# A change to a kernel

A Trainium2 kernel in raw Bass. Each change is traced through the code before it is run; then its result is given, and at the end why.

## The inputs

From the reference program:

~~~python
D_MODEL = 1024
BATCH = 1
SEQ = 1024
DEPTH = 2
DEC_BATCH = 8
DEC_SEQ = 4
PAST_LEN = 256
PAGE_SIZE = 128
N_A_LAYERS = DEPTH // 2
N_B_LAYERS = DEPTH - N_A_LAYERS
D_RNN = D_MODEL
N_RG_BLOCKS = 8
RG_BLOCK = D_RNN // N_RG_BLOCKS
RG_CONV_W = 4
RG_C = 8.0
HEAD_DIM = 64
N_HEADS = D_MODEL // (2 * HEAD_DIM)
D_K = N_HEADS * 2 * HEAD_DIM
D_V = N_HEADS * 2 * HEAD_DIM
ATTN_SCALE = HEAD_DIM ** -0.5
D_FF = 3 * D_MODEL
FFN_CONV_W = 3
N_BUCKETS = 32
MAX_DISTANCE = 128
Q_BLOCK = 128
EPS = 1e-6
NEG_INF = -1e30
kernel_name = 'yoco_rglru_diffattn_step'
~~~

The reference program's inputs, by name, type and shape:

~~~text
x_prompt: float32 [1, 1024, 1024]
x_sample: float32 [8, 4, 1024]
state_rglru_h: float32 [1, 8, 1024]
state_rglru_conv: float32 [1, 8, 3, 1024]
state_ffn_conv: float32 [2, 8, 2, 6144]
cache_k: float32 [20, 128, 8, 2, 64]
cache_v: float32 [20, 128, 8, 128]
page_table: int32 [8, 2]
rel_bias: float32 [32, 8]
norm_mix: float32 [2, 1024]
norm_ffn: float32 [2, 1024]
final_norm: float32 [1024]
rg_w_in: float32 [1, 1024, 2048]
rg_conv_w: float32 [1, 4, 1024]
rg_conv_b: float32 [1, 1024]
rg_w_a: float32 [1, 8, 128, 128]
rg_b_a: float32 [1, 1024]
rg_w_x: float32 [1, 8, 128, 128]
rg_b_x: float32 [1, 1024]
rg_lambda: float32 [1, 1024]
rg_w_out: float32 [1, 1024, 1024]
kv_norm: float32 [1024]
w_kv: float32 [1024, 2048]
attn_w_q: float32 [1, 1024, 1024]
lam_q1: float32 [1, 64]
lam_k1: float32 [1, 64]
lam_q2: float32 [1, 64]
lam_k2: float32 [1, 64]
attn_subln: float32 [1, 128]
attn_w_o: float32 [1, 1024, 1024]
ffn_w_up: float32 [2, 1024, 6144]
ffn_conv_w: float32 [2, 3, 6144]
ffn_conv_b: float32 [2, 6144]
ffn_w_down: float32 [2, 3072, 1024]
~~~

## The kernel

This version passes the check below. Parts that the changes do not touch are left out, as marked.

~~~python
from contextlib import ExitStack
import numpy as np
import concourse.bass as bass
from concourse import mybir
P = 128
D = 1024
KT = D // P
SEQ = 1024
NB, NS = 8, 4
TS = NB * NS
T = SEQ + TS
NCH = 3
CH = T // NCH
# ... lines 14 to 17 left out
NH = 8
# ... lines 19 to 32 left out
U_A = U_F0 + F_UNITS
U_O = U_A + 3 * NH
U_F1 = U_O + KT
NU = U_F1 + F_UNITS
A_RG = 0
A_OUT = A_RG + 4 * KT
A_F0 = A_OUT + KT
F_ACCS = 12 * GROUPS
A_A = A_F0 + F_ACCS
A_O = A_A + 2
A_F1 = A_O + KT
# ... lines 44 to 57 left out
def accs_after():
# ... lines 59 to 72 left out
    out += [A_O + o + 1 for o in range(KT)]
# ... lines 74 to 91 left out
SCOLS = TS + PAST
TILES = (0, 7, 1, 6, 2, 5, 3, 4)
STEPS = NH * 8
LEAD = 16
RATE = 9
PRODUCTS = (3 * NH - 2) * NCH * KT
# ... lines 98 to 101 left out
def filled(g):
    return min(LEAD + RATE * (g + 1), PRODUCTS)
def chunks_by(g, more):
    return min(LEAD + RATE * g + more, PRODUCTS) // KT
def ring_order():
    order = []
    for g in range(STEPS + 3):
        h, t = divmod(g, 8)
        if 2 <= g < STEPS + 2:
            order += [("w", g - 2, b) for b in range(halves(g - 2))]
        if g < STEPS and t == 2:
            order += [("v", h, 0), ("v", h, 1), ("v", h, 2)]
        if g < STEPS and t in (0, 2, 4):
            order.append((("scores", "weights", "output")[t // 2], h))
        if g < STEPS and t == 5:
            order.append(("turned", h))
        if g >= 3:
# ... lines 119 to 125 stand in the diff
def program(nc, I, O, S):
    F32, F32R, I32 = mybir.dt.float32, mybir.dt.float32r, mybir.dt.int32
    ALU, ACT = mybir.AluOpType, mybir.ActivationFunctionType
    X_AXIS = mybir.AxisListType.X
    with ExitStack() as ctx:
        top = [(nc.sbuf_base + 63) // 64 * 64]
        def at(name, shape, dt, offset):
# ... lines 133 to 139 left out
        X = sb("x", [P, KT, T])
# ... lines 141 to 143 left out
        XNH = sb("xn_hi", [P, KT, T], F32R)
        XNL = sb("xn_lo", [P, KT, T], F32R)
# ... lines 146 to 148 left out
        WHI = sb("w_hi", [P, 2, KT, P], F32R)
        WLO = sb("w_lo", [P, 2, KT, P], F32R)
# ... lines 151 to 153 left out
        IDENT = sb("ident", [P, P])
        EPSC = sb("eps", [P, 1])
        CARRY = sb("carriers", [P, 11])
# ... lines 157 to 162 left out
        SUBG = sb("subln_scaled", [P, 1])
# ... lines 164 to 186 left out
        TAB = at("bias_table", [BUCKETS + 1, NH], F32, a0 + 2048)
        HOT = at("one_hot", [BUCKETS + 1, LINE], F32, a0 + 4096)
        BLN = at("bias_line", [NH, LINE], F32, a0 + 4096 + 4 * LINE)
        HHI = at("h_hi", [P, 4, T], F32R, a0)
        HLO = at("h_lo", [P, 4, T], F32R, a0 + 16 * T)
# ... lines 192 to 209 left out
        V = [yr(f"v{p}", [P, KT, P]) for p in range(2)]
# ... lines 211 to 213 left out
        WTS = [zr(f"w_t{p}", [P, 512 + 512 * p]) for p in range(2)]
# ... lines 215 to 229 left out
        SOUT = fr("sample_out", [P, SBB, P])
# ... lines 231 to 237 left out
        PS = ctx.enter_context(nc.psum_tensor("psum", [P, 8, 512], F32))
        def sem(name):
            return ctx.enter_context(nc.semaphore(name))
        w_in = [sem("w_in0"), sem("w_in1")]
        w_hi, w_lo = sem("w_hi"), sem("w_lo")
        g_in = [sem("g_in0"), sem("g_in1")]
        g_hi, g_lo = sem("g_hi"), sem("g_lo")
        acc_done = sem("acc_done")
        acc_free = [sem("acc_free0"), sem("acc_free1")]
        sq_done, sum_done, sum_mm, root_done = (
            sem(n) for n in ("sq_done", "sum_done", "sum_mm", "root_done"))
        nhi_done, nlo_done, xn_free, yt_done = (
            sem(n) for n in ("nhi_done", "nlo_done", "xn_free", "yt_done"))
        x_in = [sem(f"x_in{k}") for k in range(KT)]
        c_in, lam_in, tab_in, rst_in, fst_in = (
            sem(n) for n in ("c_in", "lam_in", "tab_in", "rst_in", "fst_in"))
        pool_const, act_const, dve_const, scal_done = (
            sem(n) for n in ("pool_const", "act_const", "dve_const", "scal_done"))
        line_mm, line_read, row_out, line_out = (
            sem(n) for n in ("line_mm", "line_read", "row_out", "line_out"))
        rec_state, rec_tap, rec_used, xc_ready, xch_ready, xcl_ready, gel_ready, s_ready, sqrt_ready, h_done, y_done = (
            sem(n) for n in ("rec_state", "rec_tap", "rec_used", "xc_ready", "xch_ready", "xcl_ready",
                             "gel_ready", "s_ready", "sqrt_ready", "h_done", "y_done"))
        FS = [{n: sem(f"{n}{i}") for n in ("u_state", "u_used", "tap_done", "vc_ready", "gc_ready", "gg_ready",
                                           "hf_ready", "hh_ready", "hl_ready", "tail_out")}
              for i in range(2)]
        x_out, x_back = sem("x_out"), sem("x_back")
        w_gain = sem("w_gain")
        chunk_done, raw_done = sem("chunk_done"), sem("raw_done")
        qkh_done, qkl_done = sem("qkh_done"), sem("qkl_done")
        q_zero, qs_done, ks_done = sem("q_zero"), sem("qs_done"), sem("ks_done")
        kv_out = [sem("kv_out0"), sem("kv_out1")]
        ev_done, ev_free = sem("ev_done"), [sem("ev_free0"), sem("ev_free1")]
        bias_in = [sem("bias_in0"), sem("bias_in1")]
        s_done, ttr_done, e_done, wc_done = (
# ... lines 273 to 284 stand in the diff
        block = ctx.enter_context(nc.Block())
        def col(c, n=None):
            return COL[:, c:c + 1] if n is None else COL[:, bass.ds(n + c, 1)]
        XCS = (Z[0], XC1)
        def as_acc(line):
            return line.rearrange("p (c t) -> p c t", c=NCH)
        def acc(a):
            s = a % 2
            return PS[:, 3 * s:3 * s + 3, 0:CH]
# ... lines 294 to 302 left out
        def wait_acc(eng, a, i=None, m=0):
            eng.wait_ge(acc_done, val(a + 1, i, m))
# ... lines 305 to 309 left out
        def bank(e):
            return 6 + EV[e] % 2
        def wait_event(eng, *e):
            eng.wait_ge(ev_done, EV[e] + 1)
        def wait_event_read(eng, *e):
            eng.wait_ge(ev_free[EV[e] % 2], EV[e] // 2 + 1)
# ... lines 316 to 318 left out
        def wait_raw(eng, n):
            if n < 2:
                wait_read(eng, A_A + n)
            else:
                eng.wait_ge(raw_done, 3 * (n - 1))
# ... lines 324 to 333 left out
        def _(sp):
            def load_weights(s, u):
                sp.dma_start(WRAW[:, s], I["w"][bass.ds(u, 1)].rearrange("u p k f -> p (u k) f")
                             ).then_inc(w_in[s], 16)
            def pairs(lo, hi):
                for u in range(lo, hi):
                    sp.wait_ge(w_lo, u - 1)
                    load_weights(u % 2, u)
            def load_gates(n):
                if n >= 2:
                    sp.wait_ge(g_lo, n - 1)
                sp.dma_start(GRAW[:, n % 2], I["gates"][n]).then_inc(g_in[n % 2], 16)
            load_weights(0, 0)
            sp.dma_start(COL[:, :], I["columns"]).then_inc(c_in, 16)
# ... lines 348 to 356 left out
            def strip(h):
                line = S["line"][h:h + 1, P - 1:P - 1 + P * (LINE - 1)]
                sp.dma_start(BIAS[:, h % 2], line.rearrange("h (p m) -> p (h m)", m=LINE - 1)[:, 0:SEQ]
                             ).then_inc(bias_in[h % 2], 16)
            def sample_bias(h):
                for r in range(NS):
                    off = REL0 - PAST - r
                    sp.dma_start(SBI[r:P:NS, TS:SCOLS + NS],
                                 S["row"][h:h + 1, off:off + NKEY].to_broadcast([P // NS, NKEY])
                                 ).then_inc(sb_in, 16)
            def key_pages(h):
                for c in range(NB * NPG):
                    sp.dma_start(KC[:, c], I["cache_k"][bass.ds(page[c], 1), :, h:h + 1, :].rearrange(
                        "n d h s -> d (n h s)")).then_inc(kc_in, 16)
            def value_pages(h):
                for c in range(NB * NPG):
                    sp.dma_start(VC[:, c], I["cache_v"][bass.ds(page[c], 1), :, h:h + 1, :].rearrange(
                        "n s h e -> s (n h e)")).then_inc(vc_in, 16)
            pairs(U_A, U_A + 2)
            sp.wait_ge(line_out, 16)
# ... lines 377 to 379 left out
            sp.dma_start(PT[:, :], I["page_table"]).then_inc(pages_in, 16)
            sp.dma_start(SMK[:, :], I["sample_rows"]).then_inc(mask_in, 16)
            pairs(U_A + 2, U_A + 4)
            sp.wait_ge(pages_in, 16)
            page = [sp.value_load(PT[0:1, c:c + 1], min_val=0, max_val=NPOOL - 1)
                    for c in range(NB * NPG)]
            sp.wait_ge(x_out, 16)
# ... lines 387 to 389 left out
            for h in range(NH):
# ... lines 391 to 393 left out
                if h + 1 < NH:
                    wait_event(sp, "scores", h)
                    key_pages(h + 1)
                    wait_event_read(sp, "scores", h)
                    sample_bias(h + 1)
                if 3 * h + 7 < 3 * NH:
                    pairs(U_A + 3 * h + 7, U_A + 3 * h + 8)
                if h + 1 < NH:
                    wait_event(sp, "output", h)
                    value_pages(h + 1)
                if 0 < h < NH - 1:
                    sp.wait_ge(ttr_done, 16 * h)
# ... lines 406 to 419 stand in the diff
                sp.dma_start(O["y"][:, k, :], Y[:, k, :]).then_inc(y_out, 16)
            sp.wait_ge(y_out, 16 * KT)
            sp.wait_ge(rg_out, 32)
            for s in range(2):
                sp.wait_ge(kv_out[s], outs_by(3 * NH - 2 + s))
                sp.wait_ge(FS[s]["tail_out"], 16)
        @block.gpsimd
        def _(pool):
# ... lines 428 to 433 left out
            def split(u, used, i=None, m=0, stride=0):
                s = u % 2
                if used:
                    pool.wait_ge(acc_done, val(used, i, stride))
                pool.wait_ge(w_in[s], val(16 * (u // 2 + 1), i, 8 * m))
                pool.tensor_scalar(WHI[:, s], WRAW[:, s], 1.0, 0.0, ALU.mult, ALU.add
                                   ).then_inc(w_hi, 1)
                pool.wait_ge(w_hi, val(u + 1, i, m))
                pool.tensor_tensor(WLO[:, s], WRAW[:, s], WHI[:, s].bitcast(F32), ALU.subtract
                                   ).then_inc(w_lo, 1)
# ... lines 444 to 459 left out
            def gates(n):
                if n >= 2:
                    pool.wait_ge(acc_done, acc_diag(n - 2) + 2)
# ... lines 463 to 479 left out
            def split_scaled(n):
                u = U_A + n
                s = u % 2
                if n < 4:
                    pool.wait_ge(acc_done, AFTER[u - 2])
                else:
                    pool.wait_ge(chunk_done, 3 * (n - 3))
# ... lines 487 to 492 left out
                pool.tensor_scalar(WHI[:, s], WRAW[:, s], 1.0, 0.0, ALU.mult, ALU.add
                                   ).then_inc(w_hi, 1)
                pool.wait_ge(w_hi, u + 1)
                pool.tensor_tensor(WLO[:, s], WRAW[:, s], WHI[:, s].bitcast(F32), ALU.subtract
                                   ).then_inc(w_lo, 1)
# ... lines 498 to 515 left out
            for j in range(2):
                pool.wait_ge(chunk_done, 3 * (3 * NH + j - 3))
                split(U_O + j, 0)
            turns(U_O + 2, 2, KT // 2 - 1)
            ffn(U_F1)
        @block.tensor
        def _(pe):
            def product(s, k, a, hi, lo, start, stop, whi=WHI, wlo=WLO):
                for w, r, first, final in ((whi, hi, True, False), (wlo, hi, False, False),
                                           (whi, lo, False, True)):
                    for c in range(NCH):
                        last = pe.matmul(PS[:, 3 * (a % 2) + c, 0:CH], w[:, s, k, :],
                                         r[:, c * CH:(c + 1) * CH],
                                         start=start and first, stop=stop and final)
                return last
            def unit(u, a, i=None, m=0, stride=0, lows=None, release=False):
                pe.wait_ge(w_lo, val(u + 1, i, m))
                wait_room(pe, a, i, stride)
                for k in range(KT):
                    if lows is not None:
                        pe.wait_ge(nlo_done, lows + k + 1)
                    last = product(u % 2, k, a, XNH[:, k, :], XNL[:, k, :], k == 0, k == KT - 1)
                    if release and k < KT - 1:
                        last.then_inc(xn_free, 1)
                last.then_inc(acc_done, 1)
# ... lines 541 to 549 left out
            def bias_line():
                pe.wait_ge(tab_in, 32)
                pe.wait_ge(dve_const, 1)
                for c in range(2):
                    last = pe.matmul(PS[0:NH, 6 + c, :], TAB[:, :], HOT[:, c * 512:(c + 1) * 512],
                                     start=True, stop=True)
                last.then_inc(line_mm, 1)
                pe.wait_ge(line_read, 1)
            def diag(n):
                pe.wait_ge(g_lo, n + 1)
                pe.wait_ge(xcl_ready, n + 1)
                for g in range(2):
                    a = acc_diag(n) + g
                    wait_room(pe, a)
                    product(n % 2, g, a, XCH[:, :], XCL[:, :], True, True, GHI, GLO
                            ).then_inc(acc_done, 1)
            pe.wait_ge(pool_const, 4)
            for k in range(KT):
                pe.wait_ge(nlo_done, k + 1)
                for j in range(2):
                    if k == 0:
                        pe.wait_ge(w_lo, j + 1)
                    last = product(j, k, acc_rec(j), XNH[:, k, :], XNL[:, k, :], k == 0, k == KT - 1)
                    if k == KT - 1:
                        last.then_inc(acc_done, 1)
# ... lines 575 to 584 left out
            for k in range(KT):
                pe.wait_ge(nlo_done, KT + k + 1)
                for j in range(2):
                    if k == 0:
                        pe.wait_ge(w_lo, U_OUT + j + 1)
                        wait_room(pe, A_OUT + j)
                    last = product(j, k, A_OUT + j, XNH[:, k, :], XNL[:, k, :], k == 0, k == KT - 1)
                    if k == KT - 1:
                        last.then_inc(acc_done, 1)
# ... lines 594 to 598 left out
            def ffn(l, u0, a0, lows, norm):
# ... lines 600 to 604 left out
                def down(u, a, g, i=None):
                    pe.wait_ge(FS[l]["hl_ready"], val(2 * g + 2, i, 4))
                    for o in range(KT):
                        s = (u + o // 4) % 2
                        if o % 4 == 0:
                            pe.wait_ge(w_lo, val(u + o // 4 + 1, i, 12))
                        wait_room(pe, a + o, i, 24)
                        for t in range(2):
                            h = 2 * (g % 2) + t
                            last = product(s, 2 * (o % 4) + t, a + o, HHI[:, h, :], HLO[:, h, :],
                                           t == 0, t == 1)
                        last.then_inc(acc_done, 1)
# ... lines 617 to 631 left out
            def fill(n):
                for j in range(pos[0], min(pos[0] + n, PRODUCTS)):
                    q, k = divmod(j, KT)
                    m, c = divmod(q, NCH)
                    if j == 0:
                        wait_read(pe, A_A)
                    if q >= 2 and k == 0:
                        pe.wait_ge(raw_done, q - 1)
                    if c == 0 and k == 0:
                        pe.wait_ge(w_lo, U_A + 2 + m + 1)
                    s, cols = (U_A + m) % 2, slice(c * CH, (c + 1) * CH)
                    pe.matmul(PS[:, q % 2, 0:CH], WHI[:, s, k, :], XNH[:, k, cols],
                              start=(k == 0), stop=False)
                    pe.matmul(PS[:, q % 2, 0:CH], WLO[:, s, k, :], XNH[:, k, cols],
                              start=False, stop=False)
                    last = pe.matmul(PS[:, q % 2, 0:CH], WHI[:, s, k, :], XNL[:, k, cols],
                                     start=False, stop=(k == KT - 1))
                    if k == KT - 1:
                        last.then_inc(chunk_done, 1)
                pos[0] = min(pos[0] + n, PRODUCTS)
            def open_event(*e):
                if EV[e] >= 2:
                    pe.wait_ge(ev_free[EV[e] % 2], EV[e] // 2)
                return bank(e)
            def scores(g):
# ... lines 657 to 661 left out
                if g:
                    pe.wait_ge(ttr_done, 2 * g)
                for b in range(0, n, 512):
                    w = min(512, n - b)
                    for j, (q, k) in enumerate(((QHI, KHI), (QLO, KHI), (QHI, KLO))):
                        for c in range(2):
                            rows = slice(c * HD, (c + 1) * HD)
                            last = pe.matmul(PS[:, 2 + 2 * c + b // 512, 0:w],
                                             q[p][rows, i * P:(i + 1) * P], k[p][rows, b:b + w],
                                             start=(j == 0), stop=(j == 2))
                            if j == 2 and b + w == n:
                                last.then_inc(s_done, 1)
            def turn_weights(g):
                pe.wait_ge(wc_done, g + 1)
                for half in range(halves(g)):
                    z = open_event("w", g, half)
                    for b in range(4 * half, min(4 * half + 4, tile_of(g) + 1)):
                        last = pe.transpose(PS[:, z, (b % 4) * P:(b % 4 + 1) * P],
                                            PR0[g % 4][:, b * P:(b + 1) * P], IDENT[:, :])
                    last.then_inc(ev_done, 1)
            def values(g):
                i, p = tile_of(g), g // 8 % 2
                wait_weights_read(pe, g)
                if g % 8 == 0:
                    wait_event_read(pe, "v", g // 8, 1)
                z = open_event("o", g)
                for b in range(i + 1):
                    last = pe.matmul(PS[:, z, 0:P], WTS[g % 2][:, b * P:(b + 1) * P], V[p][:, b, :],
                                     start=(b == 0), stop=(b == i))
                last.then_inc(ev_done, 1)
            def turn_values(h):
                n = 3 * h + 2
                wait_raw(pe, n)
                for half in range(2):
                    z = open_event("v", h, half)
                    for b in range(4):
                        j = 4 * half + b
                        last = pe.transpose(PS[:, z, b * P:(b + 1) * P],
                                            RAW[n % 2][:, j * P:(j + 1) * P], IDENT[:, :])
                    last.then_inc(ev_done, 1)
                z = open_event("v", h, 2)
                pe.transpose(PS[0:TS, z, 0:P], RAW[n % 2][:, SEQ:T], IDENT[:, :]).then_inc(ev_done, 1)
            def sample_scores(h):
# ... lines 705 to 713 left out
                for bb in range(SBB):
                    for j in range(SG):
                        b = SG * bb + j
                        last = pe.matmul(PS[32 * j:32 * (j + 1), z, TS:SCOLS],
# ... lines 718 to 720 left out
                last.then_inc(ev_done, 1)
            def sample_weights(h):
# ... lines 723 to 725 left out
                for g in range(NPG):
                    last = pe.transpose(PS[:, z, (g + 1) * P:(g + 2) * P],
                                        SPR[:, TS + g * P:TS + (g + 1) * P], IDENT[:, :])
                last.then_inc(ev_done, 1)
            def sample_output(h):
# ... lines 731 to 733 left out
                z = open_event("output", h)
                for bb in range(SBB):
                    for g in range(NPG + 1):
                        for j in range(SG):
                            w = SW[:, g, :] if g < NPG else SWN[:, :]
                            v = VC[:, NPG * (SG * bb + j) + g, :] if g < NPG else VS[:, :]
                            last = pe.matmul(PS[32 * j:32 * (j + 1), z, P * bb:P * (bb + 1)], w, v,
                                             start=(g == 0), stop=(g == NPG))
                last.then_inc(ev_done, 1)
            def sample_turn(h):
                wait_event_read(pe, "output", h)
                z = open_event("turned", h)
                for bb in range(SBB):
                    last = pe.transpose(PS[:, z, P * bb:P * (bb + 1)], SOUT[:, bb, :], IDENT[:, :])
                last.then_inc(ev_done, 1)
            def turn_output(h, half):
                pe.wait_ge(on_done, h + 1)
                z = open_event("ot", h, half)
                for b in range(4):
# ... lines 753 to 767 stand in the diff
                scores(g)
                fill(RATE // 3)
                if g >= 2:
                    turn_weights(g - 2)
                if t == 2:
                    turn_values(h)
                fill(RATE // 3)
# ... lines 775 to 777 left out
                    sample_weights(h)
                if t == 4:
                    sample_output(h)
                if t == 5:
                    sample_turn(h)
                if g >= 3:
                    values(g - 3)
# ... lines 785 to 808 stand in the diff
            wait_event_read(pe, "ot", NH - 1, 1)
            ffn(1, U_F1, A_F1, 5 * KT, 3)
            wait_read(pe, A_F1 + F_ACCS - 1)
            norm_sum(4)
        @block.scalar
        def _(act):
            step = Steps(act, act_step)
            def square(r, k):
                if k >= 2:
                    act.wait_ge(sum_done, KT * r + k - 1)
                act.activation(Z[k % 2][:, 0:T], X[:, k, :], ACT.Square).then_inc(sq_done, 1)
            def high(gain, k):
                act.activation(XNH[:, k, :], X[:, k, :], ACT.Copy, scale=col(gain + k)
                               ).then_inc(nhi_done, 1)
            def root(r):
                act.wait_ge(sum_mm, 2 * r + 1)
                act.activation(RINV[:, 0:SEQ].rearrange("p (b t) -> p b t", b=2), PS[:, 6:8, :],
                               ACT.Sqrt, bias=EPSC[:, :], scale=1.0 / D).then_inc(root_done, 1)
                act.wait_ge(sum_mm, 2 * r + 2)
                act.activation(RINV[:, SEQ:T], PS[:, 6, 0:TS], ACT.Sqrt, bias=EPSC[:, :],
                               scale=1.0 / D).then_inc(root_done, 1)
# ... lines 830 to 841 left out
            for k in range(KT):
                act.dma_start(X[:, k, :], I["x"][:, k, :]).then_inc(x_in[k], 16)
# ... lines 844 to 849 left out
            def bias_line():
                act.wait_ge(line_mm, 1)
                act.activation(BLN[:, 0:SEQ].rearrange("h (c n) -> h c n", c=2), PS[0:NH, 6:8, :],
                               ACT.Copy, scale=-1.0).then_inc(line_read, 1)
                act.wait_ge(line_read, 1)
                act.wait_ge(dve_const, 3)
                act.dma_start(S["row"], BLN[:, :]).then_inc(row_out, 16)
# ... lines 857 to 863 left out
            act.activation(SPT[:, 1], SPT[:, 0], ACT.Exp, scale=-1.0).then_inc(act_const, 1)
# ... lines 865 to 870 left out
            def tap(n):
                act.wait_ge(rec_used, n + 1)
                act.activation(samples(Z[4], RW - 1)[:, :, 0:RW - 1], RST[:, n], ACT.Copy
# ... lines 874 to 877 left out
                act.activation(Z[6][:, 0:m], Z[4][:, 0:m], ACT.Identity, scale=col(C_RGW + n),
                               bias=col(C_RGB + n)).then_inc(rec_tap, 1)
            def xc_high(n):
# ... lines 881 to 883 left out
                act.activation(XCH[:, :], XCS[n % 2][:, 0:T], ACT.Copy).then_inc(xch_ready, 1)
# ... lines 885 to 888 left out
            def recurrence(n):
# ... lines 890 to 892 left out
                act.activation(as_acc(Z[6][:, 0:T]), acc(acc_diag(n)), ACT.Tanh, scale=0.5,
# ... lines 894 to 896 left out
                act.activation(as_acc(Z[1][:, 0:T]), acc(acc_diag(n) + 1), ACT.Tanh, scale=0.5,
                               bias=HBX[:, n:n + 1]).then_inc(acc_free[(acc_diag(n) + 1) % 2], 1)
                wait_read(act, acc_diag(n))
                act.activation(Z[2][:, 0:T], Z[6][:, 0:T], ACT.Tanh, scale=SP2[:, n:n + 1],
                               bias=SP2[:, n:n + 1]).then_inc(s_ready, 1)
                act.activation(Z[3][:, 0:T], Z[6][:, 0:T], ACT.Exp, scale=SPM[:, n:n + 1],
# ... lines 903 to 905 left out
            def y_high(k):
                act.wait_ge(y_done, k + 1)
                act.wait_ge(xn_free, k + 1) if k < KT - 1 else wait_acc(act, acc_gate(KT - 1))
                act.activation(XNH[:, k, :], Y[:, k, :], ACT.Copy).then_inc(nhi_done, 1)
# ... lines 910 to 926 left out
            act.dma_start(S["line"].rearrange("h (p i) -> p h i", p=P),
                          S["row"].unsqueeze(0).to_broadcast([P, NH, LINE])).then_inc(line_out, 16)
            act.dma_start(O["rg_conv"], RTAIL[:, :, :, :]).then_inc(rg_out, 16)
            act.dma_start(O["rg_h"], HTAIL[:, :, :]).then_inc(rg_out, 16)
            def ffn(l, a0):
                q = FS[l]
                TMP = (Z[6], Z[3])
                def up(g, i=None):
                    for t in range(2):
                        f = 2 * g + t
                        for v in range(2):
# ... lines 938 to 943 left out
                            act.activation(samples(Z[4 + v], FW - 1)[:, :, 0:FW - 1], src, ACT.Copy
# ... lines 945 to 954 left out
                            act.activation(TMP[v][:, 0:m], Z[4 + v][:, 0:m], ACT.Identity,
                                           scale=w0, bias=wb).then_inc(q["tap_done"], 1)
# ... lines 957 to 962 left out
                        act.activation(HHI[:, f % 4, :], Z[2][:, 0:T], ACT.Copy
# ... lines 964 to 975 left out
            for k in range(KT):
                wait_read(act, down_acc(A_F0, GROUPS - 1, k))
                act.activation(XNH[:, k, :], X[:, k, :], ACT.Copy).then_inc(nhi_done, 1)
# ... lines 979 to 981 left out
            act.dma_start(S["x"], X[:, :, :]).then_inc(x_out, 16)
            def high_qk(n):
                h, k = divmod(n, 3)
                wait_raw(act, n)
                if h >= 2:
                    act.wait_ge(s_done, 16 * (h - 1))
                elif h == 0:
                    act.wait_ge(x_out, 16)
                act.activation((QHI, KHI)[k][h % 2][:, :], RAW[n % 2][:, 0:SEQ], ACT.Copy
                               ).then_inc(qkh_done, 1)
            def sample_queries(h):
# ... lines 993 to 996 left out
                for c in range(2):
                    q = slice(c * HD, (c + 1) * HD)
                    for bb in range(SBB):
                        o = bb * (P + NS) + 8 * c
                        new = RAW[3 * h % 2][q, SEQ + bb * SG * NS:SEQ + (bb + 1) * SG * NS]
                        last = act.activation(
                            QP[q, o:o + P].rearrange("p (j y) -> p j y", j=SG)[:, :, 0:NS],
                            new.rearrange("p (j s) -> p j s", j=SG), ACT.Copy)
                last.then_inc(qs_done, 1)
            def keys_out(h):
# ... lines 1007 to 1010 left out
                act.activation(KS[:, :], RAW[n % 2][:, SEQ:T], ACT.Copy).then_inc(ks_done, 1)
            def values_out(h):
# ... lines 1013 to 1015 left out
                for half in range(2):
                    wait_event(act, "v", h, half)
                    act.activation(V[h % 2][:, 4 * half:4 * half + 4, :].rearrange("p t e -> p (t e)"),
                                   PS[:, bank(("v", h, half)), :], ACT.Copy
                                   ).then_inc(ev_free[EV["v", h, half] % 2], 1)
                wait_event(act, "v", h, 2)
                if h:
                    wait_event(act, "output", h - 1)
                act.activation(VS[0:TS, :], PS[0:TS, bank(("v", h, 2)), 0:P], ACT.Copy
                               ).then_inc(ev_free[EV["v", h, 2] % 2], 1)
            def weights_back(g):
# ... lines 1027 to 1029 left out
                for half in range(halves(g)):
                    e = ("w", g, half)
                    wait_event(act, *e)
                    lo, hi = 512 * half, min(n, 512 * half + 512)
                    act.activation(WTS[g % 2][:, lo:hi], PS[:, bank(e), 0:hi - lo], ACT.Copy
                                   ).then_inc(ev_free[EV[e] % 2], 1)
            def exponentials(g):
                h, i = g // 8, tile_of(g)
                for c in range(2):
                    act.wait_ge(ttr_done, 2 * g + c + 1)
                    pr = PR[c][g % (4 - 2 * c)][:, 0:(i + 1) * P]
                    act.activation(pr, pr, ACT.Exp, scale=-1.0, bias=MX[:, g % 4, c:c + 1],
# ... lines 1042 to 1049 left out
            def deviation(h):
                act.wait_ge(var_done, h + 1)
                act.activation(SM[:, 2], SM[:, 1], ACT.Sqrt, scale=1.0 / P).then_inc(std_done, 1)
            def output_back(h, half):
                e = ("ot", h, half)
                if h and half == 0:
                    act.wait_ge(o_out, 16 * h)
                wait_event(act, *e)
                act.activation(OTB[:, 512 * half:512 * (half + 1)], PS[:, bank(e), :], ACT.Copy,
                               scale=SUBG[:, :]).then_inc(ev_free[EV[e] % 2], 1)
                if half == 1:
# ... lines 1061 to 1066 stand in the diff
                               accum_out=SST[:, 1:2]).then_inc(sexp_done, 1)
            def sample_second(h):
                e = ("weights", h)
                wait_event(act, *e)
                if h:
                    act.wait_ge(sw_done, 2 * h)
                for g in range(NPG + 1):
                    rows = TS if g == 0 else P
                    out = SCN[:, :] if g == 0 else SC1[:, g - 1, :]
                    act.activation(out.rearrange("p (j r) -> p j r", j=SG),
                                   PS[0:rows, bank(e), g * P:(g + 1) * P].rearrange(
                                       "p (j r) -> p j r", j=SG)[:, :, 8:16], ACT.Copy
                                   ).then_inc(sc1_done, 1)
            def sample_back(h):
                e = ("output", h)
# ... lines 1082 to 1084 left out
                act.activation(SOUT[:, :, :].rearrange("p b e -> p (b e)"), PS[:, bank(e), 0:SBB * P],
                               ACT.Copy).then_inc(ev_free[EV[e] % 2], 1)
            def high_o(h):
                act.wait_ge(o_back[h], 16)
                act.activation(XNH[:, h, 0:SEQ], XNL[:, h, 0:SEQ].bitcast(F32), ACT.Copy
                               ).then_inc(nhi_done, 1)
            high_qk(0)
            sample_queries(0)
            high_qk(1)
# ... lines 1094 to 1101 stand in the diff
                    sample_second(h)
                if t == 5:
                    sample_back(h)
                if g >= 2:
                    weights_back(g - 2)
                if t == 2:
                    values_out(h)
                exponentials(g)
# ... lines 1110 to 1116 left out
                    high_qk(3 * h + 3)
                    sample_queries(h + 1)
                if t == 6 and h + 1 < NH:
                    high_qk(3 * h + 4)
                    keys_out(h + 1)
                if g >= STEPS - 6:
                    high_o(g - (STEPS - 6))
# ... lines 1124 to 1130 stand in the diff
            act.activation(OSQ[:, :, :].rearrange("p h t -> p (h t)"),
                           PS[:, bank(("squares",)), 0:NH * TS], ACT.Sqrt,
                           scale=1.0 / P, bias=EPSC[:, :]).then_inc(ev_free[EV["squares",] % 2], 1)
            weights_back(STEPS - 1)
# ... lines 1135 to 1149 stand in the diff
            ffn(1, A_F1)
            for k in range(KT):
                wait_read(act, down_acc(A_F1, GROUPS - 1, k))
                square(4, k)
            root(4)
        @block.vector
        def _(dve):
            step = Steps(dve, dve_step)
            MUL, ADD, SUB = ALU.mult, ALU.add, ALU.subtract
# ... lines 1159 to 1172 left out
            def evac_line(a, line, hist, i=None, m=0):
                wait_acc(dve, a, i, m)
                b = 3 * (a % 2)
                c2, left = 2 * CH, SEQ - 2 * CH
                dve.tensor_tensor(line[:, hist:hist + c2].rearrange("p (c t) -> p c t", c=2),
                                  PS[:, b:b + 2, 0:CH],
# ... lines 1179 to 1181 left out
                dve.tensor_tensor(samples(line, hist)[:, :, hist:hist + NS],
                                  PS[:, b + 2, left:CH].rearrange("p (b s) -> p b s", b=NB),
# ... lines 1184 to 1197 left out
            def low(m, gain, k):
                dve.wait_ge(nhi_done, KT * m + k + 1)
                dve.scalar_tensor_tensor(XNL[:, k, :], X[:, k, :], col(gain + k),
                                         XNH[:, k, :].bitcast(F32), MUL, SUB).then_inc(nlo_done, 1)
# ... lines 1202 to 1204 left out
            def low_plain(done, k):
                dve.wait_ge(nhi_done, done + k + 1)
                dve.tensor_tensor(XNL[:, k, :], X[:, k, :], XNH[:, k, :].bitcast(F32), SUB
                                  ).then_inc(nlo_done, 1)
            def add_to_x(a, k, i=None, m=0, tm=0):
                wait_acc(dve, a, i, m)
                x = X[:, k, :] if not tm else tile(X, k, i, tm)
# ... lines 1212 to 1215 left out
            dve.memset(CARRY[:, 0:1], 1.0).then_inc(dve_const, 1)
# ... lines 1217 to 1227 left out
            dve.tensor_scalar(SUBG[:, :], col(C_SUB), 1.0 - LAM_INIT, None, MUL)
# ... lines 1229 to 1242 left out
            step(dve.tensor_tensor(NLAM[:, 2:3], NLAM[:, 1:2], NLAM[:, 0:1], SUB))
            step(dve.tensor_scalar(NLAM[:, 3:4], NLAM[:, 2:3], LAM_INIT, None, SUB))
# ... lines 1245 to 1258 left out
            def xc_low(n):
                dve.wait_ge(xch_ready, n + 1)
                dve.tensor_tensor(XCL[:, :], XCS[n % 2][:, 0:T], XCH[:, :].bitcast(F32), SUB
# ... lines 1262 to 1291 left out
            def y_low(k):
                dve.wait_ge(nhi_done, KT + k + 1)
                dve.tensor_tensor(XNL[:, k, :], Y[:, k, :], XNH[:, k, :].bitcast(F32), SUB
                                  ).then_inc(nlo_done, 1)
# ... lines 1296 to 1332 left out
            def ffn(l, a0):
# ... lines 1334 to 1372 left out
                def low_h(f, i):
                    dve.wait_ge(q["hh_ready"], val(f + 1, i, 4))
                    dve.wait_ge(q["hf_ready"], val(f + 1, i, 4))
                    dve.tensor_tensor(HLO[:, f % 4, :], Z[2][:, 0:T], HHI[:, f % 4, :].bitcast(F32),
                                      SUB).then_inc(q["hl_ready"], 1)
# ... lines 1378 to 1439 left out
            def evac_chunks(upto):
                for q in range(taken[0], upto):
                    m, c = divmod(q, NCH)
                    n = m + 2
                    cols = slice(c * CH, (c + 1) * CH)
                    if c == 0:
                        line_free(n)
                    dve.wait_ge(chunk_done, q + 1)
                    if n % 3 == 0:
                        dve.scalar_tensor_tensor(RAW[n % 2][:, cols], PS[:, q % 2, 0:CH], -HD ** -0.5,
                                                 RINV[:, cols], MUL, MUL).then_inc(raw_done, 1)
                    else:
                        dve.tensor_tensor(RAW[n % 2][:, cols], PS[:, q % 2, 0:CH], RINV[:, cols], MUL
                                          ).then_inc(raw_done, 1)
                taken[0] = max(taken[0], upto)
            def output_rows(g):
                h, i = g // 8, tile_of(g)
                wait_event(dve, "o", g)
                if g >= 16 and g % 8 == 0:
                    wait_event(dve, "ot", h - 2, 1)
                e = EV["o", g]
                dve.tensor_copy(OQ[:, h % 2, i, :], PS[:, 6 + e % 2, 0:P]).then_inc(ev_free[e % 2], 1)
            def biased(g):
# ... lines 1463 to 1470 left out
                for c in range(2):
                    dve.wait_ge(s_done, 2 * g + c + 1)
                    dve.memset(CARRY[:, 1 + c:2 + c], 0.0)
                    dve.tensor_tensor_reduce(
# ... lines 1475 to 1477 left out
                        MX[:, g % 4, c:c + 1]).then_inc(ttr_done, 1)
# ... lines 1479 to 1509 left out
            def sample_biased(h):
                e = EV["scores", h]
# ... lines 1512 to 1515 left out
                dve.memset(CARRY[:, 3:4], 0.0)
                dve.tensor_tensor_reduce(SPR[:, :], PS[:, 6 + e % 2, 0:SCOLS], SBI[:, 0:SCOLS],
                                         1.0, 3e38, ADD, ALU.min, SST[:, 0:1]
                                         ).then_inc(ev_free[e % 2], 1)
# ... lines 1520 to 1524 left out
            def sample_combined(h):
                e = EV["weights", h]
                z = 6 + e % 2
                dve.wait_ge(sc1_done, 3 * h + 3)
                if h:
                    wait_event(dve, "output", h - 1)
# ... lines 1531 to 1542 left out
                dve.memset(CARRY[:, 4:5], 0.0).then_inc(ev_free[e % 2], 1)
            def sample_rows(h):
                e = EV["turned", h]
                wait_event(dve, "turned", h)
                for bb in range(SBB):
                    o = bb * (P + NS)
                    last = dve.tensor_copy(
                        OSM[:, h, bb * SG * NS:(bb + 1) * SG * NS].rearrange("p (j s) -> p j s", j=SG),
                        PS[:, 6 + e % 2, o:o + SG * 40].rearrange("p (j x) -> p j x", j=SG)[:, :, 0:NS])
                last.then_inc(ev_free[e % 2], 1)
            def low_o(h):
# ... lines 1554 to 1561 stand in the diff
                    sample_biased(h)
                if t == 3:
                    sample_combined(h)
                if t == 6:
                    sample_rows(h)
                biased(g)
                evac_chunks(chunks_by(g, RATE // 3))
                if g:
# ... lines 1570 to 1573 left out
                    sample_normalized(h)
                if h and t == 4:
                    variance(h - 1)
                if h and t == 5:
                    scaled(h - 1)
                if g == STEPS - 2:
                    wait_event_read(dve, "turned", NH - 1)
                    dve.memset(CARRY[:, 5:6], 0.0).then_inc(osm_done, 1)
# ... lines 1582 to 1587 stand in the diff
            wait_event_read(dve, "squares")
            step(dve.reciprocal(OSQ[:, :, :], OSQ[:, :, :]))
            dve.tensor_tensor(OSM[:, :, :], OSM[:, :, :], OSQ[:, :, :], MUL).then_inc(son_done, 1)
# ... lines 1591 to 1611 stand in the diff
            for k in range(KT):
                add_to_x(down_acc(A_F1, GROUPS - 1, k), k)
                add_square(4, k)
            inverse(4)
            for k in range(KT):
                dve.scalar_tensor_tensor(Y[:, k, :], X[:, k, :], col(C_GOUT + k), RINV[:, :],
                                         MUL, MUL).then_inc(yt_done, 1)
_OUTPUTS = {
# ... lines 1620 to 1655 left out
def kernel(x_prompt, x_sample, state_rglru_h, state_rglru_conv, state_ffn_conv, cache_k, cache_v,
# ... lines 1657 to 1674 left out
    def cols(*vectors):
        return np.concatenate([_tiles(v) for v in vectors], 1)
    columns = cols(
# ... lines 1678 to 1705 left out
    S = {k: nc.dram_tensor(f"scratch_{k}", s, dt.float32, kind="Internal").ap()
         for k, s in {"x": (P, KT, T), "row": (NH, LINE), "line": (NH, P * LINE),
                       "o": (P, NH, SEQ)}.items()}
    program(nc, I, O, S)
# ... lines 1710 to 1723 left out
~~~

## The check

Each version is built for the chip and then run in the instruction-level simulator with its race detector on. The run must end, and the outputs must be finite and agree with the reference within bounds. A version can fail by a data race, a semaphore race, a deadlock, NaN or inf, wrong values, a read of memory that it has not written, or a refusal by the build. The simulator fills memory that was never written with NaN and refuses most reads of bytes that still belong to an earlier tile.

## Change 1, to the kernel above

~~~diff
--- before.py
+++ after.py
@@ -119,7 +119,7 @@
             order.append(("o", g - 3))
         if g < STEPS and h and t >= 6:
             order.append(("ot", h - 1, t - 6))
-        if g == STEPS:
+        if g == STEPS - 1:
             order.append(("squares",))
     return order + [("ot", NH - 1, 0), ("ot", NH - 1, 1)]
 EV = {e: n for n, e in enumerate(ring_order())}
@@ -273,12 +273,12 @@
             sem(n) for n in ("s_done", "ttr_done", "e_done", "wc_done"))
         osq_done, var_done, std_done, on_done = (
             sem(n) for n in ("osq_done", "var_done", "std_done", "on_done"))
-        o_out, o_back = sem("o_out"), [sem(f"o_back{h}") for h in range(NH - 1)]
+        o_out, o_back = sem("o_out"), [sem(f"o_back{h}") for h in range(NH - 2)]
         pages_in, kc_in, vc_in, sb_in = (sem(n) for n in ("pages_in", "kc_in", "vc_in", "sb_in"))
         mask_in, sb_ready, sexp_done, spn_done, sc1_done, sw_done = (
             sem(n) for n in ("mask_in", "sb_ready", "sexp_done", "spn_done", "sc1_done", "sw_done"))
-        osm_done, sosq_done, sostd_done, son_done, osh_done, osl_done = (
-            sem(n) for n in ("osm_done", "sosq_done", "sostd_done", "son_done", "osh_done", "osl_done"))
+        osm_done, sosq_done, son_done, osh_done, osl_done, oth_done = (
+            sem(n) for n in ("osm_done", "sosq_done", "son_done", "osh_done", "osl_done", "oth_done"))
         rg_out = sem("rg_out")
         y_out = sem("y_out")
         dve_step, act_step = sem("dve_step"), sem("act_step")
@@ -406,14 +406,13 @@
                     strip(h + 1)
             pairs(U_O, U_O + 2)
             sp.wait_ge(chunk_done, PRODUCTS // KT)
-            for h in range(NH - 1):
+            for h in range(NH - 2):
                 sp.wait_ge(o_out, 16 * (h + 1))
                 sp.dma_start(XNL[:, h, 0:SEQ].bitcast(F32), S["o"][:, h, :]).then_inc(o_back[h], 16)
-                if h == NH - 3:
-                    wait_event(sp, "output", NH - 1)
-                    sp.wait_ge(s_done, 16 * (NH - 1))
-                    sp.wait_ge(x_out, 16)
-                    sp.dma_start(X[:, :, :], S["x"]).then_inc(x_back, 16)
+            wait_event(sp, "output", NH - 1)
+            sp.wait_ge(s_done, 16 * (NH - 1))
+            sp.wait_ge(x_out, 16)
+            sp.dma_start(X[:, :, :], S["x"]).then_inc(x_back, 16)
             pairs(U_O + 2, NU)
             for k in range(KT):
                 sp.wait_ge(yt_done, k + 1)
@@ -753,15 +752,21 @@
                     last = pe.transpose(PS[:, z, b * P:(b + 1) * P], OQ[:, h % 2, 4 * half + b, :],
                                         IDENT[:, :])
                 last.then_inc(ev_done, 1)
-            def project(ks):
-                for k in ks:
-                    pe.wait_ge(nlo_done, 4 * KT + k + 1)
-                    for j in range(2):
-                        if k == 0:
-                            pe.wait_ge(w_lo, U_O + j + 1)
-                        last = product(j, k, A_O + j, XNH[:, k, :], XNL[:, k, :], k == 0, k == KT - 1)
-                        if k == KT - 1:
-                            last.then_inc(acc_done, 1)
+            def project(k, j, chunks):
+                pe.wait_ge(nlo_done, 4 * KT + k + 1)
+                if k == 0:
+                    pe.wait_ge(w_lo, U_O + j + 1)
+                for c in chunks:
+                    cols = slice(c * CH, (c + 1) * CH)
+                    z = 3 * j + c
+                    pe.matmul(PS[:, z, 0:CH], WHI[:, j, k, :], XNH[:, k, cols],
+                              start=(k == 0), stop=False)
+                    pe.matmul(PS[:, z, 0:CH], WLO[:, j, k, :], XNH[:, k, cols],
+                              start=False, stop=False)
+                    last = pe.matmul(PS[:, z, 0:CH], WHI[:, j, k, :], XNL[:, k, cols],
+                                     start=False, stop=(k == KT - 1))
+                if k == KT - 1:
+                    last.then_inc(acc_done, 1)
             fill(LEAD)
             for g in range(STEPS):
                 h, t = divmod(g, 8)
@@ -785,24 +790,34 @@
                 fill(RATE - 2 * (RATE // 3))
                 if h and t >= 6:
                     turn_output(h - 1, t - 6)
-            turn_weights(STEPS - 2)
-            values(STEPS - 3)
+                if g == STEPS - 5:
+                    pe.wait_ge(raw_done, PRODUCTS // KT)
+                if g >= STEPS - 5:
+                    project(g - (STEPS - 5), 0, (0, 1))
             pe.wait_ge(sosq_done, 1)
             z = open_event("squares")
             pe.matmul(PS[:, z, 0:NH * TS], ONES[:, :], OSQ[:, :, :].rearrange("p h t -> p (h t)"),
                       start=True, stop=True).then_inc(ev_done, 1)
+            project(5, 0, (0, 1))
+            pe.wait_ge(ttr_done, 2 * STEPS)
+            turn_weights(STEPS - 2)
+            values(STEPS - 3)
+            for k in range(3):
+                project(k, 1, (0, 1))
             turn_weights(STEPS - 1)
-            pe.wait_ge(raw_done, PRODUCTS // KT)
-            pe.wait_ge(ttr_done, 2 * STEPS)
+            values(STEPS - 2)
+            for k in range(3, 6):
+                project(k, 1, (0, 1))
+            values(STEPS - 1)
             pe.wait_ge(osl_done, 1)
-            project(range(0, 2))
-            values(STEPS - 2)
-            project(range(2, 4))
-            values(STEPS - 1)
-            project(range(4, NH - 1))
+            for k in range(6):
+                for j in range(2):
+                    project(k, j, (2,))
             turn_output(NH - 1, 0)
             turn_output(NH - 1, 1)
-            project((NH - 1,))
+            for k in range(6, NH):
+                for j in range(2):
+                    project(k, j, range(NCH))
             for s in range(2, KT):
                 unit(U_O + s, A_O + s, release=(s == KT - 1))
             wait_event_read(pe, "ot", NH - 1, 0)
@@ -1061,6 +1076,11 @@
                     wait_event_read(act, "ot", h, 0)
                     wait_event_read(act, "ot", h, 1)
                     act.dma_start(S["o"][:, h, :], OTB[:, :]).then_inc(o_out, 16)
+            def output_high(h, half):
+                e = ("ot", h, half)
+                wait_event(act, *e)
+                act.activation(XNH[:, h, 512 * half:512 * (half + 1)], PS[:, bank(e), :], ACT.Copy,
+                               scale=SUBG[:, :]).then_inc(nhi_done if half else oth_done, 1)
             def sample_exponentials(h):
                 wait_event_read(act, "scores", h)
                 act.activation(SPR[:, :], SPR[:, :], ACT.Exp, scale=-1.0, bias=SST[:, 0:1],
@@ -1094,8 +1114,11 @@
             keys_out(0)
             for g in range(STEPS):
                 h, t = divmod(g, 8)
-                if h and t == 7:
+                if 0 < h < NH - 1 and t == 7:
                     output_back(h - 1, 0)
+                if g == STEPS - 1:
+                    act.wait_ge(chunk_done, PRODUCTS // KT)
+                    output_high(NH - 2, 0)
                 if h > 1 and t == 0:
                     output_back(h - 2, 1)
                 if t == 3:
@@ -1124,7 +1147,7 @@
                 if g == STEPS - 2:
                     act.wait_ge(osm_done, 1)
                     act.activation(OSQ[:, :, :], OSM[:, :, :], ACT.Square).then_inc(sosq_done, 1)
-            output_back(NH - 2, 1)
+            output_high(NH - 2, 1)
             weights_back(STEPS - 2)
             square_sum(STEPS - 4)
             wait_event(act, "squares")
@@ -1135,15 +1158,11 @@
             act.wait_ge(son_done, 1)
             act.activation(XNH[:, :, SEQ:T], OSM[:, :, :], ACT.Copy, scale=SUBG[:, :]
                            ).then_inc(osh_done, 1)
-            high_o(NH - 2)
             for g in range(STEPS - 3, STEPS):
                 square_sum(g)
             deviation(NH - 1)
             for half in range(2):
-                e = ("ot", NH - 1, half)
-                wait_event(act, *e)
-                act.activation(XNH[:, NH - 1, 512 * half:512 * (half + 1)], PS[:, bank(e), :], ACT.Copy,
-                               scale=SUBG[:, :]).then_inc(nhi_done if half else osh_done, 1)
+                output_high(NH - 1, half)
             act.dma_start(FST[:, :, :, :], I["ffn_state"][1]).then_inc(fst_in, 16)
             norm_after_units(3, A_O, C_GFFN1, KT - 1)
             act.wait_ge(fst_in, 32)
@@ -1554,8 +1573,21 @@
                 dve.wait_ge(nhi_done, 4 * KT + h + 1)
                 dve.tensor_tensor(XNL[:, h, 0:SEQ], XNL[:, h, 0:SEQ].bitcast(F32),
                                   XNH[:, h, 0:SEQ].bitcast(F32), SUB).then_inc(nlo_done, 1)
+            def output_low(h, half):
+                e = EV["ot", h, half]
+                cols = slice(512 * half, 512 * (half + 1))
+                dve.wait_ge(*((nhi_done, 4 * KT + h + 1) if half else (oth_done, h - NH + 3)))
+                dve.scalar_tensor_tensor(XNL[:, h, cols], PS[:, 6 + e % 2, :], SUBG[:, :],
+                                         XNH[:, h, cols].bitcast(F32), MUL, SUB
+                                         ).then_inc(ev_free[e % 2], 1)
+                if half:
+                    wait_event_read(dve, "ot", h, 0)
+                    wait_event_read(dve, "ot", h, 1)
+                    dve.memset(CARRY[:, 6 + h - (NH - 2):7 + h - (NH - 2)], 0.0).then_inc(nlo_done, 1)
             for g in range(STEPS):
                 h, t = divmod(g, 8)
+                if g == STEPS - 1:
+                    output_low(NH - 2, 0)
                 if g >= 4:
                     output_rows(g - 4)
                 if t == 1:
@@ -1582,6 +1614,7 @@
                 evac_chunks(chunks_by(g, 2 * (RATE // 3)))
                 if g >= STEPS - 6:
                     low_o(g - (STEPS - 6))
+            output_low(NH - 2, 1)
             output_rows(STEPS - 4)
             combine(STEPS - 1)
             output_rows(STEPS - 3)
@@ -1591,21 +1624,12 @@
             dve.wait_ge(osh_done, 1)
             dve.scalar_tensor_tensor(XNL[:, :, SEQ:T], OSM[:, :, :], SUBG[:, :],
                                      XNH[:, :, SEQ:T].bitcast(F32), MUL, SUB).then_inc(osl_done, 1)
-            low_o(NH - 2)
             output_rows(STEPS - 2)
             output_rows(STEPS - 1)
             variance(NH - 1)
             scaled(NH - 1)
             for half in range(2):
-                e = EV["ot", NH - 1, half]
-                cols = slice(512 * half, 512 * (half + 1))
-                dve.wait_ge(*((nhi_done, 4 * KT + NH) if half else (osh_done, 2)))
-                dve.scalar_tensor_tensor(XNL[:, NH - 1, cols], PS[:, 6 + e % 2, :], SUBG[:, :],
-                                         XNH[:, NH - 1, cols].bitcast(F32), MUL, SUB
-                                         ).then_inc(ev_free[e % 2], 1)
-            dve.wait_ge(ev_free[EV["ot", NH - 1, 0] % 2], EV["ot", NH - 1, 0] // 2 + 1)
-            dve.wait_ge(ev_free[EV["ot", NH - 1, 1] % 2], EV["ot", NH - 1, 1] // 2 + 1)
-            dve.memset(CARRY[:, 6:7], 0.0).then_inc(nlo_done, 1)
+                output_low(NH - 1, half)
             dve.wait_ge(x_back, 16)
             norm_after_units(3, A_O, 5, C_GFFN1)
             ffn(1, A_F1)
~~~

### Trace

1. Hunks in order.
 - `ring_order`: `("squares",)` is appended at g == STEPS-1 = 63 instead of 64.
 - Semaphores: `o_back` shrinks from 7 to 6, `sostd_done` goes and `oth_done` arrives.
 - sp: six `o_back` loads, then X reloaded.
 - pe: `project(k, j, chunks)` works per chunk. It is called for k 0..4 inside the loop at g 59..63, in banks 0 and 1, and the tail is reordered.
 - act: `output_high` replaces the DRAM trip for head 6.
 - dve: `output_low` for heads 6 and 7, with carriers at CARRY columns 6 and 7.

2. Ring order. NH = 8, STEPS = 64. At g = 63 the list receives w(61), then o(60), then ot(6,1), then squares. At g = 64 it receives w(62), o(61); at g = 65, w(63), o(62); at g = 66, o(63); then ot(7,0), ot(7,1). PE at g = 63 issues turn_weights(61), values(60), turn_output(6,1). After the loop it issues squares, turn_weights(62), values(61), turn_weights(63), values(62), values(63), ot(7,0), ot(7,1). Both sequences agree, so each `open_event` waits for the event two places earlier.

3. Parities around squares. TILES[6] = 3 and TILES[7] = 4. Step 62 has tile 3, 4 blocks, presumably one half; step 63 has tile 4, 5 blocks, two halves. With squares at index E: w62 is E+1, o61 E+2, w63 halves E+3 and E+4, o62 E+5, o63 E+6, ot70 E+7, ot71 E+8. ot61 is E-1, o60 E-2, and w61 (tile 2, one half) E-3. ot(6,0) belongs to g = 62: w60, o59, ot60, so it is E-4.

4. `ev_free` counts completed reads per parity, so readers of one parity must increment in event order. Parity of E: ot60 (E-4, dve), o60 (E-2, dve), squares (E, act), o61 (E+2, dve), w63b (E+4, act), o63 (E+6, dve), ot71 (E+8). Other parity: w61 (E-3, act), ot61 (E-1, dve), w62 (E+1, act), w63a (E+3, act), o62 (E+5, dve), ot70 (E+7, dve). PE writes each event only after the event two back is read, and a reader waits for `ev_done` of its event, so increments on one parity are serial.

5. ot60 is at E-4. Does anything read it in time? At g = 62 PE writes it after o59. Act runs `output_high(6,0)` at the start of g = 63, after waiting `chunk_done` = PRODUCTS//KT = 22*3 = 66. Dve runs `output_low(6,0)` at the start of its g = 63. PE at g = 63 runs scores(63), fill and turn_weights(61) (E-3), which needs the event at E-5, o59. Then values(60) at E-2 needs ot60 read by dve. Dve waits `oth_done` >= 6-8+3 = 1, given by act after chunk_done 66.

6. Is chunk 66 issued before PE blocks? PRODUCTS = 528. `filled(g)` = 16+9(g+1) reaches 528 at g = 56. PE therefore issues all fills by g = 56. No cycle there.

7. PE at g = 59 waits `raw_done` >= 66. Dve evacuates with `chunks_by(g, more)` = min(16+9g+more, 528)//8. At g = 57, 16+513+3 = 532, so all 66 are taken. Dve at g = 57 does not depend on PE g = 59. Banks 0 and 1 are then free of chunk data, and bank 2 is still the scores bank: scores use 2+2c+b//512, banks 2..5. `project(.., 0, (0,1))` writes banks 0 and 1. That explains chunk 2 and j = 1 being held back: bank 3*1+0 = 3 and 4.

8. `project(k, 1, (0,1))` writes banks 3 and 4, after `ttr_done` >= 128, which completes every score read of all 64 tiles. c = 2 writes banks 2 and 5, later. Score reads are done by dve `ttr_done`, hence closed. Does `start=(k == 0)` in bank 0 stand undisturbed until k = 7? Nobody else writes banks 0 and 1. For each bank the three products of k = 0 come first with start on the first only. Per the Trainium skill's PSUM page first_mm clears the whole bank's bits; each chunk has its own bank, so no group clears another.

9. nlo waits: `project` at g = 59 needs nlo_done >= 4*KT+1 = 33. `low_o(0)` runs on dve at the end of g = 58 (STEPS-6); `high_o(0)` on act at g = 58, waiting `o_back[0]`. So project k at g = 59+k waits on low_o(k) at dve g = 58+k. Dve step 58+k needs only PE events earlier than 59+k. k = 4: low_o(4) at g = 62; PE g = 63. k = 5: low_o(5) at g = 63; PE after squares.

10. Is `o_back[h]` satisfiable for h = 5? `output_back(5,1)` runs on act at h > 1 and t = 0 with h-2, so h = 7, g = 56: head 5. `output_back(5,0)` at t = 7, h = 6, g = 55. `0 < h < NH-1` keeps h = 1..6, heads 0..5. o_out reaches 96. SP waits `chunk_done` 66 before the XNL loads, so PE's reads of XNL have finished. The loads come after `pairs(U_O, U_O+2)`, which wait on w_lo U_O-1 and U_O, as before. WLO for U_O+j requires pool's `chunk_done` 3*(24+j-3) = 63, 66; PE reaches both at g <= 56. Closed.

11. XNH head 6 by act. `output_high(6,0)` writes XNH[:, 6, 0:512] after chunk_done 66, so old reads are over. XNL[:, 6] by dve waits oth_done, transitively after the same. Copy scaled by SUBG, and the transposed OQ is the data output_back used. Same arithmetic as head 7. SUBG is [P,1] in SBUF, one PSUM input; legal.

12. nhi_done order on act. Values: high_o(k) gives 33+k. high_o(5) at the end of g = 63 gives 38; `output_high(6,1)` gives 39 = 4*KT+7, and dve waits 4*KT+6+1 = 39. Head 7: `output_high(7,0)` gives oth 2, dve waits 7-8+3 = 2; half 1 gives 40. Closed. nlo_done: low_o(5) 38, output_low(6,1) memset 39, head 7 40; project(6) waits 39. The memset waits for `ev_free` of both halves, so both writes are complete.

13. `output_low(6,0)` on dve at g = 63 needs act's output_high(6,0), at act's g = 63 start. Act by then has finished g = 62, including `act.wait_ge(osm_done, 1)`, and weights_back(60), exponentials(62). `osm_done` comes from dve at g = 62, which waits `turned` 7 read. Dve g = 62 does not wait on act g = 63. Fine.

14. Is `output_low(6,1)` possible? It comes after dve's g = 63, which includes output_rows(59), biased(63), low_o(5). low_o(5) waits act's high_o(5) at act g = 63, which follows weights_back(61) and exponentials(63). weights_back(61) needs event E-3: PE writes before values(60). exponentials(63) needs ttr 128 from dve biased(63), which needs scores(63), before PE's blocking at values(60). Act `output_high(6,1)` waits ev_done of E-1, PE's turn_output(6,1), requiring E-3 read and on_done >= 7 (the printed `scaled(h-1)` at t = 5). PE at g = 63 project(4) needs nlo 37, dve g = 62. Closed.

15. Then PE waits `sosq_done` 1 (act g = 62), opens squares needing o60's read (E-2). Dve's output_rows(60) comes after `output_low(6,1)`, which needs only E-1, already issued. Good. project(5) needs nlo 38; issued. turn_weights(62) opens E+1, needing E-1 read: output_low(6,1). It also needs wc_done 63, from combine(62), at dve g = 63. values(61) opens E+2, needs squares read by act. Act order: weights_back(62) first, waiting E+1; square_sum(60); then squares. PE issues w62 before values(61), so act proceeds. square_sum(60) needs output_rows(60) on dve.

16. Dve tail: output_rows(60), combine(63), output_rows(61) (waits E+2), then squares read, son_done. PE: values(61) waits squares read by act, act has it. project(0..2,1); turn_weights(63): E+3 needs w62 read, E+4 needs o61 read by dve. values(62) E+5 needs weights of 62 read and E+3 read, by act's weights_back(63), which follows squares. values(63) E+6 needs E+4 read. All before `osl_done`, which needs act osh_done and dve. Dve output_rows(62) follows osl; E+5 and E+6 can both be outstanding, different banks. Closed.

17. Sample columns. Chunk 2 is columns 704..1055 (CH = 352), while chunks 0 and 1 stop at 704 and exclude 1024..1055. Only `(2,)` reads sample columns, after osl_done. Act writes XNH[:, :, SEQ:T] while PE reads columns below 704: disjoint. `osh_done` now counts 1 only, with its single wait of 1.

18. X reload. SP now waits six o_out, then output 7, then s_done 112, the same gates. Regions overlaid on X: head 7's tiles use p = 1 and QHI[1]; the left-out layout decides, and the gates are unchanged. It may issue earlier? Previously it was placed after h = 5's load as well: NH-3 = 5. Same position.

19. CARRY has 11 columns; columns 6 and 7 are used. Whether column 7 is used by a left-out line (the ring of carriers up to 10) is not shown; such memsets are on dve in order and carry no data, so values are unaffected. `acc_done` for A_O: project(7,0) range then project(7,1), increments 1 each in order. k = 7, j = 0 increments once after c = 2. Good. `wait_acc` of A_O follows all three banks, since matmuls complete in order.

20. RAW half-order: act's early `output_high` waits event ot60 before weights_back(61), and PE must issue ot60 at g = 62, which needs E-6's read (w60, act weights_back(60) at g = 62). Done before. on_done 7 arrives at dve g = 61. `line_free` and OTB are untouched.

21. Forecast: the tail looks consistent. The riskiest access is PE's early write of banks 0 and 1 at g = 59, closed by `pe.wait_ge(raw_done, PRODUCTS // KT)`; the riskiest wait is the ot60 read before values(60), closed by the chunk wait being met by g = 56. A remaining doubt is the hidden overlays and carriers.

Verdict before the run: it passes the check (chance of passing: 77 in 100).

### Result

The version passed the check.

## Why change 1 passed

A near version deadlocked:

~~~text
DeadlockException: Deadlock detected!
simulate(): machine quiescent with 17 timeline(s) still parked — deadlock:
  Core 0: PE waits for ACT, ACT waits for PE.
  Core 0: PE is stuck at I-14118 (Matmult, kernel.py:678): ev_free1 (Sem185) is 109 and must be >= 110. ACT I-21953 (Activation, kernel.py:1049) would add 1, but ACT is stuck at it; 6 more instructions would add to it.
  Core 0: ACT is stuck at I-21953 (Activation, kernel.py:1049): ev_done (Sem183) is 221 and must be >= 222. PE I-14119 (Matmult, kernel.py:678) would add 1, but comes 1 instr
~~~

From that version to this one:

~~~diff
--- before.py
+++ after.py
@@ -1117,4 +1117,7 @@
                 if 0 < h < NH - 1 and t == 7:
                     output_back(h - 1, 0)
+                if g == STEPS - 1:
+                    act.wait_ge(chunk_done, PRODUCTS // KT)
+                    output_high(NH - 2, 0)
                 if h > 1 and t == 0:
                     output_back(h - 2, 1)
@@ -1145,7 +1148,5 @@
                     act.wait_ge(osm_done, 1)
                     act.activation(OSQ[:, :, :], OSM[:, :, :], ACT.Square).then_inc(sosq_done, 1)
-            act.wait_ge(chunk_done, PRODUCTS // KT)
-            for half in range(2):
-                output_high(NH - 2, half)
+            output_high(NH - 2, 1)
             weights_back(STEPS - 2)
             square_sum(STEPS - 4)
@@ -1586,4 +1587,6 @@
             for g in range(STEPS):
                 h, t = divmod(g, 8)
+                if g == STEPS - 1:
+                    output_low(NH - 2, 0)
                 if g >= 4:
                     output_rows(g - 4)
@@ -1612,6 +1615,5 @@
                 if g >= STEPS - 6:
                     low_o(g - (STEPS - 6))
-            for half in range(2):
-                output_low(NH - 2, half)
+            output_low(NH - 2, 1)
             output_rows(STEPS - 4)
             combine(STEPS - 1)
~~~

The tightest place is the two-bank event ring at g = 63. `TILES[5]` is 5, so step 61 has six blocks and two halves. Counting `ring_order()` gives ot(6,0) = 219, w(61,0) = 220, w(61,1) = 221, o(60) = 222, ot(6,1) = 223 and squares = 224. `open_event` makes PE wait for `ev_free1` >= 110 before w(61,1), so 219 must be read first.

This version reads it at the top of g = 63. Act runs `output_high(NH - 2, 0)` before `weights_back(g - 2)`, and Vector runs `output_low(NH - 2, 0)`, which increments `ev_free`. Act's added `chunk_done` wait is safe, because PE has issued all 528 products by g = 56. Event 219 is issued at g = 62.

The near version put both halves after the loops. Its message fits exactly: PE needs `ev_free1` 110 and has 109, while ACT needs `ev_done` 222, which is event 221. ACT therefore sat in `weights_back(61)` waiting for w(61,1). PE waited for 219 to be read, and that read needed an `output_high` later on ACT's own queue. The rule comes from the code and is confirmed by the message. The pass itself settles nothing about the chip.

The trace in hindsight. Steps 6 and 13 show that the early reads can proceed, but the dependency they protect was missed.
- Step 3: "w61 (tile 2, one half)" is false. It is tile 5 with two halves, at E-4 and E-3, so ot60 is E-5, not E-4.
- Step 4: "Parity of E: ot60" is false; 219 is odd and E = 224 is even.
- Step 5: "E-5, o59" is false; o59 is E-6 and E-5 is ot60. "values(60) at E-2 needs ot60 read" is false; it needs w(61,0), and w(61,1) needs ot60. Step 21 repeats this.
- Step 17: "Only `(2,)` reads" is false; `range(NCH)` for k = 6, 7 also reads chunk 2, later.
- Step 20: "E-6's read (w60" is false; w60 is E-7.

Steps 3 ("presumably"), 18 and 19 rested on left-out lines. The pass settles those doubts for the simulator.

To carry over. When a change moves the reader of an event in a two-slot ring, number the events with the real tile table and both halves, then check that the reader's queue does not first wait on the event two places later.
